# A change to a kernel

A Trainium2 kernel in raw Bass. Each change is traced through the code before it is run; then its result is given, and at the end why.

## The inputs

From the reference program:

~~~python
D_MODEL = 2048
BATCH = 1
SEQ = 256
DEPTH = 1
DEC_BATCH = 8
DEC_SEQ = 8
PAST_LEN = 256
PAGE_SIZE = 128
GLA_HEADS = 4
GLA_DK = 128
GLA_DV = 256
GLA_KW = GLA_HEADS * GLA_DK
GLA_VW = GLA_HEADS * GLA_DV
GLA_RANK = 16
GLA_TAU = 16.0
GLA_CHUNK = 64
FOX_HEADS = 8
FOX_DH = 128
FOX_W = FOX_HEADS * FOX_DH
FOX_BLOCK = 128
D_FF = ((8 * D_MODEL + 3 * 256 - 1) // (3 * 256)) * 256
EPS = 1e-6
IN_SPLITS = (GLA_KW, GLA_KW, GLA_VW, GLA_VW, GLA_RANK, FOX_W, FOX_W, FOX_W, FOX_HEADS, D_MODEL, D_MODEL)
D_IN = 2 * GLA_KW + 2 * GLA_VW + GLA_RANK + 3 * FOX_W + FOX_HEADS + 2 * D_MODEL
kernel_name = 'gla_fox_parallel_hybrid_step'
_drawn_inputs = setup_inputs
def setup_inputs(seed: int = 0) -> dict:
    key = jax.random.key(seed)
    ks = jax.random.split(key, 24)
    f32 = jnp.float32
    n_pages = PAST_LEN // PAGE_SIZE
    n_pool = (DEC_BATCH * n_pages * 5) // 4
    nrm = lambda k, shape, scale: jax.random.normal(k, shape, f32) * scale
    gain = lambda k, shape: 1.0 + 0.02 * jax.random.normal(k, shape, f32)
    page_table = jax.random.permutation(ks[6], n_pool)[: DEC_BATCH * n_pages].reshape(DEC_BATCH, n_pages).astype(jnp.int32)
    return {
        'x_prompt': nrm(ks[0], (BATCH, SEQ, D_MODEL), 1.0),
        'x_sample': nrm(ks[1], (DEC_BATCH, DEC_SEQ, D_MODEL), 1.0),
        'cache_k': nrm(ks[2], (DEPTH, n_pool, PAGE_SIZE, FOX_HEADS, FOX_DH), 1.0),
        'cache_v': nrm(ks[3], (DEPTH, n_pool, PAGE_SIZE, FOX_HEADS, FOX_DH), 1.0),
        'cache_lf': jax.nn.log_sigmoid(2.0 + jax.random.normal(ks[4], (DEPTH, n_pool, PAGE_SIZE, FOX_HEADS), f32)),
        'state_gla': nrm(ks[5], (DEPTH, DEC_BATCH, GLA_HEADS, GLA_DK, GLA_DV), 0.5),
        'page_table': page_table,
        'g_attn': gain(ks[7], (DEPTH, D_MODEL)),
        'w_in': nrm(ks[8], (DEPTH, D_MODEL, D_IN), D_MODEL ** -0.5),
        'w_gla_a2': nrm(ks[9], (DEPTH, GLA_RANK, GLA_KW), GLA_RANK ** -0.5),
        'b_gla_a': nrm(ks[10], (DEPTH, GLA_KW), 0.1),
        'b_fox_f': 2.0 + nrm(ks[11], (DEPTH, FOX_HEADS), 0.1),
        'g_gla_norm': gain(ks[12], (DEPTH, GLA_VW)),
        'w_pa': nrm(ks[13], (DEPTH, GLA_VW, D_MODEL), GLA_VW ** -0.5),
        'w_pb': nrm(ks[14], (DEPTH, FOX_W, D_MODEL), FOX_W ** -0.5),
        'w_o': nrm(ks[15], (DEPTH, D_MODEL, D_MODEL), D_MODEL ** -0.5),
        'g_ffn': gain(ks[16], (DEPTH, D_MODEL)),
        'w_gate': nrm(ks[17], (DEPTH, D_MODEL, D_FF), D_MODEL ** -0.5),
        'w_up': nrm(ks[18], (DEPTH, D_MODEL, D_FF), D_MODEL ** -0.5),
        'w_down': nrm(ks[19], (DEPTH, D_FF, D_MODEL), D_FF ** -0.5),
        'g_final': gain(ks[20], (D_MODEL,)),
    }
def setup_inputs(seed=0):
    import zlib
    import numpy as np
    out = dict(_drawn_inputs(seed))
    spreads = {}
    factors = {'g_gla_norm': 8.0, 'g_ffn': 4.158, 'g_final': 8.266, 'cache_lf': 3.441}
    for name, (base, spread) in spreads.items():
        noise = np.random.default_rng([zlib.crc32(name.encode()), seed]).standard_normal(out[name].shape)
        drawn = base * np.exp(spread * noise) if base else spread * noise
        out[name] = __import__('jax').numpy.asarray(drawn.astype(out[name].dtype))
    for name, factor in factors.items():
        out[name] = (out[name] * factor).astype(out[name].dtype)
    return out
~~~

## The kernel

This version passes the check below. Parts that the changes do not touch are left out, as marked.

~~~python
from contextlib import ExitStack
import numpy as np
import concourse.bass as bass
from concourse import mybir
F32 = mybir.dt.float32
F32R = mybir.dt.float32r
I32 = mybir.dt.int32
I8 = mybir.dt.int8
ALU = mybir.AluOpType
ACT = mybir.ActivationFunctionType
AX = mybir.AxisListType.X
ds = bass.ds
P = 128
EPS = 1e-6
NEVER = -3.0e38
SLOTS = 4
LEAD = 2
UNIT = 8
D, SEQ, NB, NT = 2048, 256, 8, 8
SAMPLE = NB * NT
T = SEQ + SAMPLE
GH, DK, DV = 4, 128, 256
FH, DH = 8, 128
PAGE, PAGES, POOL = 128, 2, 20
RANK = 16
KT = D // P
VT = DV // P
CH = 64
NC = SEQ // CH
CHUNKS, CT = 4, 11
# ... lines 31 to 44 left out
TURNS, JOBS = GH, 20
# ... lines 46 to 52 left out
J_PROJECT = 1
J_MERGE = J_PROJECT + TURNS * JOBS
J_OUT = J_MERGE + 2 * KT
J_FFN = J_OUT + KT
J_CHUNK = 2 * CT + KT
# ... lines 58 to 71 stand in the diff
fox_qk_done fox_v_turned fox_logits_done fox_max_ready fox_tok_copies fox_exp_ready fox_probs_ready
fox_max_s_ready fox_probs_turned fox_probs_t_ready fox_exp_s_ready fox_norm_s_ready fox_probs_s_turned
# ... lines 74 to 85 left out
def hybrid_step(nc, xT, cache_kT, cache_v, cache_lf, state_gla, page_table, gains_in, w_gla_a2, w_narrow, w_project,
                w_merge, w_out, w_gate_up, w_down_a, w_down_b, yT, state_prompt, state_sample, kT, vT, lfT):
    with ExitStack() as ctx:
# ... lines 89 to 93 left out
        a_high = sb("a_high", [P, KT, T], F32R)
        a_low = sb("a_low", [P, KT, T], F32R)
        b_high = sb("b_high", [P, KT, T], F32R)
        b_low = sb("b_low", [P, KT, T], F32R)
        gates = sb("gates", [P, 2 * KT, T])
        fox_qkv = sb("fox_qkv", [P, 2, 3, T])
        rstd_x = sb("rstd_x", [P, T])
        aux = sb("aux", [P, T])
# ... lines 102 to 106 left out
        def part(at, *shape, rows=P, start=0):
            n = 1
            for s in shape:
                n *= s
            v = area[start:start + rows, at:at + n]
            if len(shape) == 2:
                v = v.rearrange("p (a b) -> p a b", a=shape[0])
            return v
# ... lines 115 to 129 stand in the diff
        states_s = part(2048, NB, DV)
        decay = part(4096, T)
# ... lines 132 to 144 left out
        probs_s = part(5248, 2, 5 * SAMPLE)
        o_s = part(5248, 2, DH)
        own_st = part(5504, 2, P, rows=SAMPLE)
# ... lines 148 to 162 stand in the diff
        rtmp = part(960, T)
# ... lines 164 to 169 left out
        ones = sb("ones", [P, P])
        causal = sb("causal", [P, P])
        causal_s = sb("causal_s", [P, 2, SAMPLE])
# ... lines 173 to 178 left out
        gains = sb("gains", [P, 61])
        pages = sb("pages", [1, NB * PAGES], I32)
        c_tok = sb("c_tok", [P, 4, FH])
# ... lines 182 to 184 left out
        def bank(b, a=0, n=512, rows=P):
            return psum[0:rows, b, a:a + n]
        def bank3(b, a, m, n, rows=P):
            return psum[0:rows, b, a:a + m * n].rearrange("p (m n) -> p m n", m=m)
# ... lines 189 to 196 left out
        on = {name: ctx.enter_context(nc.semaphore(name)) for name in SIGNALS}
# ... lines 198 to 200 left out
        def _(sp):
# ... lines 202 to 216 left out
            sp.wait_ge(on["pages_landed"], 16)
            page = []
            for n in range(NB * PAGES):
                page.append(ds(sp.value_load(pages[0:1, n:n + 1], min_val=0, max_val=POOL - 1), 1))
                if n == NB:
                    load(SLOTS, w_project[SLOTS - U_PROJECT])
            for i in range(TURNS):
                for s in range(TURN_UNITS):
# ... lines 225 to 230 stand in the diff
                                         ).then_inc(on["lf_past_landed"], 16)
                    if s == 5:
                        sp.wait_ge(on["fox_pv_done"], 2 * i)
                        sp.dma_start(states_s, state_gla[:, i, :, :].rearrange("b k v -> k b v")
                                     ).then_inc(on["states_landed"], 16)
                    for j, at in enumerate((22, 30)):
                        if at <= s < at + 2:
                            if s == at and j == 0:
                                sp.wait_ge(on["gla_inter_done"], i + 1)
                                sp.wait_ge(on["gla_squares"], 4 * (i + 1))
# ... lines 241 to 277 left out
            for g in range(0, 4, 2):
                sp.wait_ge(on[f"y_ready_{g}"], 1)
                sp.dma_start(yT[:, 4 * g:4 * g + 4, :], gates[:, 8 * g + 4:8 * g + 8, :]).then_inc(on["y_stored"], 16)
            sp.wait_ge(on["y_stored"], 64)
        @block.gpsimd
        def _(pool):
            steps = [0]
            def link(instruction):
                steps[0] += 1
                instruction.then_inc(on["pool_steps"], 1)
                pool.wait_ge(on["pool_steps"], steps[0])
            pool.memset(ones[:, :], 1.0).then_inc(on["ones_ready"], 1)
# ... lines 290 to 301 stand in the diff
            link(pool.affine_select(out=keep_p[0:CH, :], in_=keep_p[0:CH, :], compare_op=ALU.is_ge,
                                    fill=0.0, base=0, pattern=[[1, CH]], channel_multiplier=-1))
            for rows, at in ((P, CH + 32), (CH, 0)):
                keep = keep_s[0:rows, :]
                link(pool.memset(keep, 1.0))
                link(pool.affine_select(out=keep, in_=keep, compare_op=ALU.is_ge, fill=0.0, base=-at,
                                        pattern=[[-NT, 4], [0, NT]], channel_multiplier=1))
                link(pool.affine_select(out=keep, in_=keep, compare_op=ALU.is_ge, fill=0.0, base=at,
                                        pattern=[[1, 32]], channel_multiplier=-1))
            link(pool.memset(own_four[:, :, :], 1.0))
# ... lines 312 to 323 stand in the diff
                link(pool.affine_select(out=causal_t, in_=causal_t, compare_op=ALU.is_ge,
# ... lines 325 to 341 stand in the diff
                    pool.wait_ge(on["fox_qk_done"], head)
                for at in (0, SAMPLE):
                    rows = slice(at, at + SAMPLE)
                    of_batches = ident[rows, rows].rearrange("p (a j h) -> p a j h", a=2, h=FH)[:, :, :, head:head + 1]
                    link(pool.tensor_copy(batch_rows[rows, :, :].rearrange("p a (j x) -> p a j x", j=4),
                                          of_batches.to_broadcast([SAMPLE, 2, 4, 32])))
                pool.sem_inc(on["batch_rows_ready"], 1)
            pool.wait_ge(on["lf_stored"], 16)
# ... lines 350 to 354 left out
        def _(act):
            steps = [0]
            def link(instruction):
                steps[0] += 1
                instruction.then_inc(on["scalar_steps"], 1)
                act.wait_ge(on["scalar_steps"], steps[0])
# ... lines 361 to 368 left out
            def softplus(e, z, name):
# ... lines 370 to 398 stand in the diff
                if s in (11, 12):
# ... lines 400 to 462 left out
            def merged_high(m):
                act.wait_ge(on["merged_ready"], m + 1)
                act.activation(a_high[:, m, :], gates[:, tile_a(m), :], ACT.Copy).then_inc(on["merged_high_ready"], 1)
            def scaled_high(m):
# ... lines 467 to 469 left out
                act.activation(square, gates[:, tile_a(m), :], ACT.Square).then_inc(on["square_ready"], 1)
            def y_feature(m):
                act.wait_ge(on["resid_final"], m + 1)
                act.activation(square, gates[:, tile_a(m), :], ACT.Square).then_inc(on["y_square_ready"], 1)
                act.activation(gates[:, tile_b(m), :], gates[:, tile_a(m), :], ACT.Copy,
# ... lines 475 to 481 stand in the diff
                act.wait_ge(on[f"x_landed_{c}"], 16)
# ... lines 483 to 494 stand in the diff
                    if i == 0:
# ... lines 496 to 540 left out
        def _(dve):
            steps = [0]
            def link(instruction):
                steps[0] += 1
                instruction.then_inc(on["vector_steps"], 1)
                dve.wait_ge(on["vector_steps"], steps[0])
            def prepare(u):
# ... lines 548 to 551 left out
                dve.tensor_tensor(low[:, u % SLOTS, 0:n], raw[:, u % SLOTS, 0:n], high[:, u % SLOTS, 0:n].bitcast(F32),
                                  ALU.subtract).then_inc(on["low_ready"], 1)
# ... lines 554 to 558 left out
            def log_sigmoid(z, e):
# ... lines 560 to 566 stand in the diff
                    last = dve.scalar_tensor_tensor(out=q_dec, in0=out, scalar=DK ** -0.5, in1=q_dec if i else rstd_x[:, :],
                                                    op0=ALU.mult, op1=ALU.mult)
                elif k == K:
                    dve.tensor_tensor(k_inv, out, k_inv, ALU.mult)
                    last = dve.tensor_tensor(k_end_f, out, k_end_f, ALU.mult)
                elif k in (R0, R1):
                    link(dve.tensor_tensor(silu_r[:, k - R0, :], out, rstd_x[:, :], ALU.mult))
                    dve.sem_inc(on["r_ready"], 1)
                    dve.sem_inc(on["jobs_read"], 1)
                    return
                elif k < GATES:
                    j, n = (k - FOX) // 3, (k - FOX) % 3
                    if i:
                        dve.wait_ge(on[f"kv_stored_{j}"], 32 * i)
                    if n == 0:
                        last = dve.scalar_tensor_tensor(out=fox_qkv[:, j, n, :], in0=out, scalar=DH ** -0.5, in1=rstd_x[:, :],
                                                        op0=ALU.mult, op1=ALU.mult)
                    else:
                        last = dve.tensor_tensor(fox_qkv[:, j, n, :], out, rstd_x[:, :], ALU.mult)
                else:
# ... lines 587 to 593 stand in the diff
                    dve.wait_ge(on["x_rstd_rough"], 1)
                    refine(rstd_x[:, :], mean_x, tmp_x)
# ... lines 596 to 611 stand in the diff
                    dve.wait_ge(on["constants_ready"], 1)
# ... lines 613 to 648 stand in the diff
                return dve.scalar_tensor_tensor(out=states_s[:, b, :], in0=states_s[:, b, :], scalar=decay[:, end:end + 1],
                                                in1=bank(2 + 2 * (b % 4 // 2) + b // 4, (b % 2) * DV, DV), op0=ALU.mult, op1=ALU.add)
            def silu(i, j):
# ... lines 652 to 655 left out
                link(dve.scalar_tensor_tensor(out=silu_r[:, j, :], in0=silu_r[:, j, :],
# ... lines 657 to 663 stand in the diff
                    for a, n, t in ((0, NC, CH), (SEQ, NB, NT)):
                        bv = b[:, a:a + n * t].rearrange("p (c t) -> p c t", t=t)
                        link(dve.tensor_tensor(k_end_f[:, a:a + n * t].rearrange("p (c t) -> p c t", t=t),
                                               bv[:, :, t - 1:t].to_broadcast([P, n, t]), bv, ALU.subtract))
                    dve.sem_inc(on["to_end_ready"], 1)
# ... lines 669 to 719 left out
                if s == 20:
                    dve.wait_ge(on["gla_turned_back"], i + 1)
                    dve.tensor_tensor(silu_r[:, :, 0:SEQ], silu_r[:, :, 0:SEQ], psum[:, 6:8, SEQ:2 * SEQ], ALU.mult)
                    for a in range(2):
                        for j in range(VT):
                            of_half = silu_r[:, j, SEQ + 32 * a:SEQ + 32 * a + 32].rearrange("p (b t) -> p b t", t=NT)
                            last = dve.tensor_tensor(of_half, of_half, bank(6 + j, P * a, 160).rearrange("p (b y) -> p b y", y=40)[:, :, 0:NT],
# ... lines 727 to 733 left out
            def fox(i, j, step):
                head = 2 * i + j
                if step == 0:
                    dve.wait_ge(on["gla_low_ready"], i + 1)
                    dve.wait_ge(on["fox_qk_done"], head + 1)
                    for a in range(2):
                        c = c_tok[:, 2 + a, head:head + 1]
                        dve.tensor_scalar(probs_s[:, a, 0:2 * P], bank(4 + a, 0, 2 * P), c, None, ALU.add)
                        last = dve.scalar_tensor_tensor(out=probs_s[:, a, 2 * P:], in0=bank(4 + a, 2 * P, SAMPLE), scalar=c,
# ... lines 743 to 782 left out
                dve.tensor_tensor(a, bank((J_MERGE + m) % 2, 0, T), a, ALU.mult).then_inc(on["jobs_read"], 1)
# ... lines 784 to 788 left out
                dve.sem_inc(on["jobs_read"], 1)
# ... lines 790 to 800 left out
                dve.sem_inc(on["jobs_read"], 1)
# ... lines 802 to 813 left out
            def down_read(c, m, final):
# ... lines 815 to 817 left out
                dve.sem_inc(on["jobs_read"], 1)
                if final:
                    dve.sem_inc(on["resid_final"], 1)
# ... lines 821 to 826 left out
            for c in range(8):
                for k in (2 * c, 2 * c + 1):
                    dve.wait_ge(on["x_high_ready"], k + 1)
# ... lines 830 to 854 stand in the diff
                        fox(i, j, s - at)
# ... lines 856 to 897 left out
                        dve.sem_inc(on["jobs_read"], 1)
# ... lines 899 to 903 left out
                        dve.sem_inc(on["jobs_read"], 1)
# ... lines 905 to 927 left out
        def _(pe):
            def multiply(u, k0, x_high, x_low, b, first, last, ready=None, between=None):
                pe.wait_ge(on["low_ready"], u + 1)
                tiles = tiles_of(u)
                for n in range(tiles):
                    k = k0 + n
                    if ready:
                        ready(k)
                    w_high = high[:, u % SLOTS, n * P:(n + 1) * P]
                    w_low = low[:, u % SLOTS, n * P:(n + 1) * P]
                    pe.matmul(bank(b, 0, T), w_high, x_high[:, k, :], start=first and n == 0, stop=False, skip_group_check=True)
                    pe.matmul(bank(b, 0, T), w_high, x_low[:, k, :], start=False, stop=False, skip_group_check=True)
                    done = pe.matmul(bank(b, 0, T), w_low, x_high[:, k, :], start=False, stop=last and n == tiles - 1,
                                     skip_group_check=True)
                    if n == tiles - 1:
                        done.then_inc(on["units_multiplied"], 1)
                    if between:
                        between(n)
            def turn(out, in_, rows, at=0):
                return pe.transpose(out, in_, ident[at:at + rows, at:at + rows])
# ... lines 948 to 986 stand in the diff
                    pe.wait_ge(on["jobs_read"], J_PROJECT + JOBS * i + K + 1)
# ... lines 988 to 1028 left out
                if s == 15 and n == 2:
# ... lines 1030 to 1035 left out
                    for m in range(2):
                        for r in range(4):
                            rows = slice(32 * r, 32 * r + 32)
# ... lines 1039 to 1049 left out
            def fox(i, j, step, n):
# ... lines 1051 to 1064 left out
                if step == -1 and n == 1:
                    pe.wait_ge(on["keys_landed"], 16 * NB * PAGES * (head + 1))
                    for a in range(2):
# ... lines 1068 to 1071 left out
                        for r in range(4):
                            last = add(psum[32 * r:32 * r + 32, 4 + a, 2 * P:2 * P + SAMPLE], q[:, SEQ + 32 * a:SEQ + 32 * a + 32],
                                       k[:, SEQ:T], stop=r == 3)
                    last.then_inc(on["fox_qk_done"], 1)
# ... lines 1076 to 1081 stand in the diff
                            pe.wait_ge(on["fox_probs_st_ready"], 2 * head)
                    if n < 3:
                        rows = P if n < 2 else SAMPLE
# ... lines 1085 to 1121 left out
                if step == 4 and n == 1:
                    pe.wait_ge(on["values_landed"], 16 * NB * PAGES * (head + 1))
                    for a in range(2):
                        for g in range(PAGES):
                            for r in range(4):
                                last = add(psum[32 * r:32 * r + 32, 4 + a, 0:DH], probs_st[:, PAGES * a + g, 32 * r:32 * r + 32],
                                           values[:, PAGES * (4 * a + r) + g, :], stop=g == 1 and r == 3)
                    last.then_inc(on["fox_spv_done"], 1)
                if step == 5:
# ... lines 1131 to 1136 stand in the diff
                    if n == 1:
                        add(bank(3, P, P), v_tok[:, 0, :], probs_t[:, 1, :], start=True)
# ... lines 1139 to 1152 left out
            for c in range(KT // 2):
                for u, b in ((2 * (c // 4), 6), (2 * (c // 4) + 1, J_PROJECT % 2)):
                    pe.wait_ge(on["low_ready"], u + 1)
                    for k in (2 * c, 2 * c + 1):
                        pe.wait_ge(on["x_low_ready"], k + 1)
# ... lines 1158 to 1163 left out
                        if n == UNIT - 1:
                            done.then_inc(on["units_multiplied"], 1)
            for i in range(TURNS):
# ... lines 1167 to 1175 stand in the diff
                    pe.wait_ge(on["fox_out_read"], FH)
            pe.wait_ge(on["gla_low_ready"], TURNS)
            for m in range(2 * KT):
                job = J_MERGE + m
                pe.wait_ge(on["jobs_read"], job - 1)
# ... lines 1181 to 1186 left out
            for s in range(2 * KT):
                job = J_OUT + s // 2
# ... lines 1189 to 1198 left out
            for c in range(CHUNKS):
                for s in range(4 * CT):
                    job = J_FFN + J_CHUNK * c + s // 2
# ... lines 1202 to 1207 left out
                for m in range(KT):
                    job = J_FFN + J_CHUNK * c + 2 * CT + m
# ... lines 1210 to 1223 left out
def _lay_out(inputs):
# ... lines 1225 to 1243 left out
    gains = np.zeros((P, 61), np.float32)
# ... lines 1245 to 1266 left out
def kernel(**inputs):
# ... lines 1268 to 1280 left out
    def prompt(t, *shape):
# ... lines 1282 to 1287 left out
~~~

## The check

Each version is built for the chip and then run in the instruction-level simulator with its race detector on. The run must end, and the outputs must be finite and agree with the reference within bounds. A version can fail by a data race, a semaphore race, a deadlock, NaN or inf, wrong values, a read of memory that it has not written, or a refusal by the build. The simulator fills memory that was never written with NaN and refuses most reads of bytes that still belong to an earlier tile.

## Change 1, to the kernel above

~~~diff
--- before.py
+++ after.py
@@ -58,14 +58,18 @@
 V0, V1, Q, K, R0, R1, FOX, GATES = 0, 1, 2, 3, 4, 5, 6, 12
 G_ATTN, G_FFN, G_FINAL, G_GLA, B_GLA, B_FOX = 0, KT, 2 * KT, 3 * KT, 3 * KT + GH * VT, 3 * KT + GH * VT + GH
 FOX_AT = (21, 31)
+FIRST_BANK = {J_PROJECT + Q: 3, J_PROJECT + K: 4}
+FIRST_READ = {J_PROJECT + Q: 0, J_PROJECT + K: 0, J_PROJECT + R0: 2, J_PROJECT + R1: 3}
+def bank_of(job):
+    return FIRST_BANK.get(job, job % 2)
 SIGNALS = """
 weights_landed_0 weights_landed_1 weights_landed_2 weights_landed_3 pages_landed gains_landed a2_landed lf_past_landed
 x_landed_0 x_landed_1 x_landed_2 x_landed_3 x_landed_4 x_landed_5 x_landed_6 x_landed_7
 x_back_0 x_back_1 x_back_2 x_back_3 states_landed keys_landed values_landed
 state_prompt_stored state_sample_stored kv_stored_0 kv_stored_1 lf_stored y_stored
 high_ready low_ready units_multiplied jobs_read vector_steps scalar_steps pool_steps
-ones_ready ident_ready constants_ready scan_ready x_high_ready x_low_ready x_squared x_summed x_sum_spread x_mean_ready x_rstd_rough
-z_row_ready e_row_ready lf_rows_ready ga1_ready a2_multiplied z_all_ready e_all_ready c_rows_ready c_turned bias_done causal_turned head_rows_ready bias_ready batch_rows_ready
+ones_ready ident_ready constants_ready scan_ready x_high_ready x_low_ready x_squared x_summed x_summed_pool x_sum_spread x_mean_ready x_rstd_rough
+z_row_ready e_row_ready lf_rows_ready ga1_ready a2_multiplied a2_read causal_read z_all_ready e_all_ready c_rows_ready bias_done head_rows_ready bias_ready batch_rows_ready
 to_end_ready decay_ready gla_turned gla_v_ready gla_attn_ready gla_states_done gla_intra_done gla_sample_done
 gla_states_ready gla_states_s_ready gla_o_done gla_inter_done r_ready swish_exp_ready gla_squares
 gla_mean_ready gla_rstd_rough gla_o_scaled gla_turned_back gla_out_ready gla_high_ready gla_low_ready gla_k_own_ready attn_zeroed own_rows_ready
@@ -115,15 +119,15 @@
         x_raw = gates[:, 0:KT, :]
         decay_all = gates[:, 24:28, :]
         gla_v = gates[:, 28:32, :].rearrange("p a b -> p (a b)")[:, 0:3 * DV].rearrange("p (c v) -> p c v", c=3)
-        squares_x = gates[:, 16:20, :].rearrange("p (c a) b -> p c (a b)", c=2)
-        sum_x = gates[:, 20:22, :].rearrange("p a b -> p (a b)")
+        squares_x = gates[:, 16:32, :].rearrange("p (c a) b -> p c (a b)", c=8)
         mean_x, tmp_x = gates[:, 16, :], gates[:, 17, :]
         z_all, e_all = gates[:, 16:20, :], gates[:, 20:24, :]
         scan_gla = gates[:, 8, :]
-        z_row, e_row, lf_rows = (gates[0:FH, 28 + n, :] for n in range(3))
+        z_row, e_row, lf_rows = (gates[0:FH, 25 + n, :] for n in range(3))
+        c_rows = gates[64:64 + FH, 27, :]
+        spare = gates[:, 9:16, :].rearrange("p a b -> p (a b)")
         attn_p = aux[:, 0:2 * CH].rearrange("p (c t) -> p c t", c=2)
         attn_s = aux[:, 2 * CH:2 * CH + P]
-        c_rows = aux[64:64 + FH, :]
         k_tok = part(0, 2, DK)
         k_own = part(256, 2, DK)
         states = part(1024, NC, DV)
@@ -148,15 +152,15 @@
         probs_st = part(5888, 2 * PAGES, P)
         bias_s = b_high[:, KT - 1, :]
         bias_p = b_low[:, KT - 1, 0:SEQ]
-        scan_fox = part(320, T, rows=FH)
-        ga1 = part(640, T, rows=RANK, start=32)
-        w_a2 = part(960, GH * DK, rows=RANK, start=32)
-        lf_past = part(1472, PAGES, NB * FH)
-        later = part(1600, P)
-        causal_t = part(1728, SAMPLE, rows=SAMPLE)
-        causal_four = part(0, 2, P, rows=SAMPLE)
-        minus_head = part(256, NB * FH)
-        c_four = part(1792, 2, P, rows=FH, start=64)
+        scan_fox = spare[0:FH, 0:T]
+        lf_past = spare[:, 320:448].rearrange("p (g n) -> p g n", g=PAGES)
+        later = spare[:, 448:576]
+        causal_t = spare[0:SAMPLE, 576:640]
+        causal_four = spare[0:SAMPLE, 640:896].rearrange("p (a n) -> p a n", a=2)
+        minus_head = spare[:, 896:960]
+        c_four = spare[64:64 + FH, 960:1216].rearrange("p (a n) -> p a n", a=2)
+        w_a2 = spare[32:32 + RANK, 1216:1728]
+        ga1 = spare[32:32 + RANK, 1728:2048]
         square = part(0, T)
         sum_sq = part(320, T)
         rstd = part(640, T)
@@ -225,6 +229,9 @@
                     u = U_PROJECT + TURN_UNITS * i + s
                     if u > SLOTS:
                         load(u, w_project[u - U_PROJECT])
+                    if i == 0 and s == 6:
+                        sp.wait_ge(on["x_sum_spread"], 1)
+                        sp.wait_ge(on["x_low_ready"], KT)
                     if i == 0 and 6 <= s < 10:
                         for n in range(4 * (s - 6), 4 * (s - 6) + 4):
                             sp.dma_start(lf_past[:, n % PAGES, FH * (n // PAGES):FH * (n // PAGES) + FH], cache_lf[page[n], :, :].rearrange("o k h -> (o k) h")
@@ -290,12 +297,7 @@
             link(pool.memset(ident[:, :], 0.0))
             pool.affine_select(out=ident[:, :], in_=ident[:, :], compare_op=ALU.not_equal, fill=1.0, base=0,
                                pattern=[[-1, P]], channel_multiplier=1).then_inc(on["ident_ready"], 1)
-            link(pool.memset(scan_fox, 1.0))
-            link(pool.memset(scan_fox[:, 0:1], 0.0))
-            link(pool.memset(scan_fox[:, SEQ:T].rearrange("p (c t) -> p c t", t=NT)[:, :, 0:1], 0.0))
-            pool.wait_ge(on["ones_ready"], 1)
-            link(pool.affine_select(out=later, in_=ones[:, :], compare_op=ALU.is_gt, fill=0.0, base=0,
-                                    pattern=[[-1, P]], channel_multiplier=1))
+            pool.memset(aux[:, 0:2 * CH + P], 0.0).then_inc(on["attn_zeroed"], 1)
             link(pool.memset(keep_p[:, :], 1.0))
             link(pool.affine_select(out=keep_p[:, :], in_=keep_p[:, :], compare_op=ALU.is_ge,
                                     fill=0.0, base=CH, pattern=[[1, CH]], channel_multiplier=-1))
@@ -312,12 +314,28 @@
             for base, pattern, mult in ((0, [[-NT, 2], [-80, 2], [-32, 2]], 1), (NT - 1, [[NT, 2], [80, 2], [32, 2]], -1)):
                 link(pool.affine_select(out=own_four[:, :, :], in_=own_four[:, :, :], compare_op=ALU.is_ge,
                                         fill=0.0, base=base, pattern=pattern, channel_multiplier=mult))
+            link(pool.memset(causal[:, :], 0.0))
+            link(pool.affine_select(out=causal[:, :], in_=causal[:, :], compare_op=ALU.is_ge, fill=NEVER,
+                                    base=0, pattern=[[-1, P]], channel_multiplier=1))
+            for c in (2, 4, 6):
+                pool.wait_ge(on["x_squared"], c + 1)
+                link(pool.tensor_tensor(squares_x[:, 0, :], squares_x[:, 0, :], squares_x[:, c, :], ALU.add))
+            pool.sem_inc(on["x_summed_pool"], 1)
+            pool.wait_ge(on["x_low_ready"], KT)
+            pool.wait_ge(on["x_squared"], KT // 2)
+            link(pool.memset(scan_gla, 1.0))
+            link(pool.memset(scan_gla[:, 0:SEQ].rearrange("p (c t) -> p c t", t=CH)[:, :, 0:1], 0.0))
+            pool.memset(scan_gla[:, SEQ:T].rearrange("p (c t) -> p c t", t=NT)[:, :, 0:1], 0.0
+                        ).then_inc(on["scan_ready"], 1)
+            link(pool.memset(scan_fox, 1.0))
+            link(pool.memset(scan_fox[:, 0:1], 0.0))
+            link(pool.memset(scan_fox[:, SEQ:T].rearrange("p (c t) -> p c t", t=NT)[:, :, 0:1], 0.0))
+            pool.wait_ge(on["ones_ready"], 1)
+            link(pool.affine_select(out=later, in_=ones[:, :], compare_op=ALU.is_gt, fill=0.0, base=0,
+                                    pattern=[[-1, P]], channel_multiplier=1))
             link(pool.memset(minus_head, 0.0))
             link(pool.affine_select(out=minus_head, in_=minus_head, compare_op=ALU.not_equal,
                                     fill=-1.0, base=-64, pattern=[[0, NB], [-1, FH]], channel_multiplier=1))
-            link(pool.memset(causal[:, :], 0.0))
-            link(pool.affine_select(out=causal[:, :], in_=causal[:, :], compare_op=ALU.is_ge, fill=NEVER,
-                                    base=0, pattern=[[-1, P]], channel_multiplier=1))
             link(pool.memset(causal_t, 0.0))
             for base, pattern, mult in ((0, [[-NT, NB], [0, NT]], 1), (NT - 1, [[NT, NB], [0, NT]], -1),
                                         (0, [[1, SAMPLE]], -1)):
@@ -325,17 +343,8 @@
                                         fill=NEVER, base=base, pattern=pattern, channel_multiplier=mult))
             link(pool.tensor_copy(causal_four.rearrange("p a (r x) -> p a r x", r=4), four_times(causal_t)))
             pool.sem_inc(on["constants_ready"], 1)
-            pool.wait_ge(on["x_low_ready"], KT)
-            pool.wait_ge(on["x_squared"], KT // 2)
-            link(pool.memset(scan_gla, 1.0))
-            link(pool.memset(scan_gla[:, 0:SEQ].rearrange("p (c t) -> p c t", t=CH)[:, :, 0:1], 0.0))
-            pool.memset(scan_gla[:, SEQ:T].rearrange("p (c t) -> p c t", t=NT)[:, :, 0:1], 0.0
-                        ).then_inc(on["scan_ready"], 1)
             pool.wait_ge(on["lf_rows_ready"], 1)
             pool.dma_start(lfT[:, :], lf_rows).then_inc(on["lf_stored"], 16)
-            pool.wait_ge(on["c_turned"], 1)
-            pool.wait_ge(on["bias_done"], 1)
-            pool.memset(aux[:, 0:2 * CH + P], 0.0).then_inc(on["attn_zeroed"], 1)
             pool.wait_ge(on["scan_ready"], 1)
             for head in range(FH):
                 if head:
@@ -370,29 +379,38 @@
                 link(act.activation(e, z, ACT.Abs))
                 link(act.activation(e, e, ACT.Exp, scale=-1.0))
                 act.activation(e, e, ACT.Ln, bias=1.0).then_inc(on[name], 1)
+            def square_x(c):
+                act.activation(squares_x[:, c, :], x_raw[:, 2 * c:2 * c + 2, :].rearrange("p a b -> p (a b)"), ACT.Square
+                               ).then_inc(on["x_squared"], 1)
             def first_turn(s):
-                if s == 2:
+                if s < 2:
+                    for c in ((2, 3, 4), (5, 6, 7))[s]:
+                        square_x(c)
+                if s == 3:
+                    act.wait_ge(on["x_low_ready"], KT)
+                    act.wait_ge(on["x_squared"], KT // 2)
+                    act.dma_start(w_a2, w_gla_a2[:, :]).then_inc(on["a2_landed"], 16)
+                if s == 4:
                     act.wait_ge(on["x_mean_ready"], 1)
                     link(act.activation(rstd_x[:, :], mean_x, ACT.Ln))
                     act.activation(rstd_x[:, :], rstd_x[:, :], ACT.Exp, scale=-0.5).then_inc(on["x_rstd_rough"], 1)
-                if s == 3:
+                if s == 6:
+                    act.wait_ge(on["z_all_ready"], 1)
+                    softplus(e_all[:, 0, :], z_all[:, 0, :], "e_all_ready")
+                if s == 9:
                     act.wait_ge(on["z_row_ready"], 1)
                     softplus(e_row, z_row, "e_row_ready")
-                if s == 4:
-                    act.wait_ge(on["z_all_ready"], 1)
-                    softplus(e_all[:, 0, :], z_all[:, 0, :], "e_all_ready")
-                if s == 8:
+                if s == 26:
                     act.wait_ge(on["z_all_ready"], 2)
                     softplus(e_all[:, 1:4, :], z_all[:, 1:4, :], "e_all_ready")
             def gla(i, s):
-                if s == (5 if i == 0 else 0):
+                if s == (7 if i == 0 else 0):
                     act.wait_ge(on["to_end_ready"], i + 1)
                     act.activation(decay, decay_all[:, i, :], ACT.Exp, scale=1.0 / 16).then_inc(on["decay_ready"], 1)
                     act.activation(k_inv, decay_all[:, i, :], ACT.Exp, scale=-1.0 / 16).then_inc(on["decay_ready"], 1)
                     act.activation(k_end_f, k_end_f, ACT.Exp, scale=1.0 / 16).then_inc(on["decay_ready"], 1)
                 if s == 10:
                     act.wait_ge(on["gla_turned"], i + 1)
-                    act.wait_ge(on["lf_stored"], 16)
                     act.activation(gla_v[:, 0:2, :], bank3(2, 0, 2, DV), ACT.Copy).then_inc(on["gla_v_ready"], 1)
                     act.activation(gla_v[:, 2, :], bank(3, 0, DV), ACT.Copy).then_inc(on["gla_v_ready"], 1)
                     act.activation(k_tok, bank3(5, 0, 2, DK), ACT.Copy).then_inc(on["gla_v_ready"], 1)
@@ -475,7 +493,6 @@
                                scale=gains[:, G_FINAL + m:G_FINAL + m + 1]).then_inc(on["y_feat_ready"], 1)
             act.preload_act_table_set("natural_log_exp_and_others")
             act.dma_start(gains[:, :], gains_in[:, :]).then_inc(on["gains_landed"], 16)
-            act.dma_start(w_a2, w_gla_a2[:, :]).then_inc(on["a2_landed"], 16)
             prepare(0)
             act.wait_ge(on["gains_landed"], 16)
             for c in range(8):
@@ -483,12 +500,10 @@
                 for k in (2 * c, 2 * c + 1):
                     act.activation(a_high[:, k, :], x_raw[:, k, :], ACT.Copy, scale=gains[:, G_ATTN + k:G_ATTN + k + 1]
                                    ).then_inc(on["x_high_ready"], 1)
-                if c >= 2:
-                    act.wait_ge(on["x_summed"], max(1, c - 2))
-                act.activation(squares_x[:, c % 2, :], x_raw[:, 2 * c:2 * c + 2, :].rearrange("p a b -> p (a b)"), ACT.Square
-                               ).then_inc(on["x_squared"], 1)
                 if c in (0, 3, 4):
                     prepare(1 + (0, 3, 4).index(c))
+            square_x(0)
+            square_x(1)
             for i in range(TURNS):
                 for s in range(TURN_UNITS):
                     prepare(U_PROJECT + TURN_UNITS * i + s + LEAD)
@@ -560,7 +575,7 @@
                 return dve.scalar_tensor_tensor(out=z, in0=z, scalar=0.0, in1=e, op0=ALU.min, op1=ALU.subtract)
             def job_read(i, k):
                 dve.wait_ge(on["units_multiplied"], U_PROJECT + TURN_UNITS * i + 2 * k + 2)
-                out = bank((J_PROJECT + JOBS * i + k) % 2, 0, T)
+                out = bank(bank_of(J_PROJECT + JOBS * i + k), 0, T)
                 if k in (V0, V1):
                     last = dve.tensor_tensor(v_f[:, k - V0, :], out, rstd_x[:, :], ALU.mult)
                 elif k == Q:
@@ -587,7 +602,13 @@
                     last = dve.tensor_tensor(gates[:, 8 * i + k - GATES, :], out, rstd_x[:, :], ALU.mult)
                 last.then_inc(on["jobs_read"], 1)
             def first_turn(s):
-                if s == 2:
+                if s < 2:
+                    for c in ((3,), (5, 7))[s]:
+                        dve.wait_ge(on["x_squared"], c + 1)
+                        link(dve.tensor_tensor(squares_x[:, 1, :], squares_x[:, 1, :], squares_x[:, c, :], ALU.add))
+                    if s == 1:
+                        dve.sem_inc(on["x_summed"], 1)
+                if s == 4:
                     dve.wait_ge(on["x_sum_spread"], 1)
                     link(dve.tensor_scalar(mean_x, bank(7, 0, T), 1.0 / D, EPS, ALU.mult, ALU.add))
                     dve.sem_inc(on["x_mean_ready"], 1)
@@ -596,16 +617,21 @@
                     dve.wait_ge(on["units_multiplied"], 3)
                     dve.tensor_tensor(ga1, psum[32:32 + RANK, 6, 0:T], rstd_x[32:32 + RANK, :], ALU.mult
                                       ).then_inc(on["ga1_ready"], 1)
+                    dve.sem_inc(on["jobs_read"], 1)
+                if s == 6:
+                    dve.wait_ge(on["a2_multiplied"], 1)
+                    dve.tensor_scalar(z_all[:, 0, :], bank(2, 0, T), gains[:, B_GLA:B_GLA + 1], None, ALU.add
+                                      ).then_inc(on["z_all_ready"], 1)
+                if s == 7:
+                    dve.wait_ge(on["e_all_ready"], 1)
+                    dve.wait_ge(on["scan_ready"], 1)
+                    link(log_sigmoid(z_all[:, 0, :], e_all[:, 0, :]))
+                    link(dve.tensor_tensor_scan(decay_all[:, 0, :], scan_gla, z_all[:, 0, :], 0.0, ALU.mult, ALU.add))
+                if s == 9:
                     link(dve.tensor_tensor(z_row, bank(6, 0, T, FH), rstd_x[0:FH, :], ALU.mult))
-                    dve.sem_inc(on["jobs_read"], 1)
                     link(dve.tensor_scalar(z_row, z_row, gains[0:FH, B_FOX:B_FOX + 1], None, ALU.add))
                     dve.sem_inc(on["z_row_ready"], 1)
-                if s == 4:
-                    for h in range(GH):
-                        dve.wait_ge(on["a2_multiplied"], h + 1)
-                        last = dve.tensor_scalar(z_all[:, h, :], bank(2 + h, 0, T), gains[:, B_GLA + h:B_GLA + h + 1], None, ALU.add)
-                        if h in (0, 3):
-                            last.then_inc(on["z_all_ready"], 1)
+                if s == 12:
                     dve.wait_ge(on["e_row_ready"], 1)
                     link(dve.scalar_tensor_tensor(out=lf_rows, in0=z_row, scalar=0.0, in1=e_row, op0=ALU.min, op1=ALU.subtract))
                     dve.sem_inc(on["lf_rows_ready"], 1)
@@ -613,36 +639,36 @@
                     link(dve.tensor_tensor_scan(c_rows, scan_fox, lf_rows, 0.0, ALU.mult, ALU.add))
                     dve.tensor_copy(c_four.rearrange("p a (r x) -> p a r x", r=4), four_times(c_rows[:, SEQ:T])
                                     ).then_inc(on["c_rows_ready"], 1)
-                if s == 5:
-                    dve.wait_ge(on["e_all_ready"], 1)
-                    dve.wait_ge(on["scan_ready"], 1)
-                    link(log_sigmoid(z_all[:, 0, :], e_all[:, 0, :]))
-                    link(dve.tensor_tensor_scan(decay_all[:, 0, :], scan_gla, z_all[:, 0, :], 0.0, ALU.mult, ALU.add))
-                if s == 7:
-                    dve.wait_ge(on["c_turned"], 1)
-                    dve.tensor_copy(c_tok[:, :, :], bank3(2, 0, 4, FH))
+                if s == 19:
                     dve.wait_ge(on["ident_ready"], 1)
                     dve.tensor_tensor(head_rows[:, :], ident[:, 0:FH], ident[:, SAMPLE:SAMPLE + FH], ALU.add
                                       ).then_inc(on["head_rows_ready"], 1)
-                    dve.wait_ge(on["causal_turned"], 1)
-                    dve.tensor_copy(causal_s[:, :, :], bank3(5, 0, 2, SAMPLE))
                     dve.wait_ge(on["bias_done"], 1)
-                    own, prompt = bank(6, 0, SAMPLE, SAMPLE), bank(6, SAMPLE, SEQ, SAMPLE)
+                    own, prompt, past = bank(3, 0, SAMPLE, SAMPLE), bank(3, SAMPLE, SEQ, SAMPLE), bank(2, 256, SEQ, SAMPLE)
                     dve.tensor_copy(bias_s[0:SAMPLE, SEQ:T], own)
+                    dve.tensor_copy(bias_s[0:SAMPLE, 0:SEQ], past)
                     link(dve.tensor_copy(bias_p[0:SAMPLE, :], prompt))
                     dve.tensor_tensor(bias_s[SAMPLE:P, SEQ:T], own, bias_s[0:SAMPLE, SEQ:T].bitcast(F32), ALU.subtract)
-                    dve.tensor_tensor(bias_p[SAMPLE:P, :], prompt, bias_p[0:SAMPLE, :].bitcast(F32), ALU.subtract)
-                if s == 9:
-                    dve.wait_ge(on["bias_done"], 2)
-                    past = bank(7, 0, SEQ, SAMPLE)
-                    link(dve.tensor_copy(bias_s[0:SAMPLE, 0:SEQ], past))
-                    dve.tensor_tensor(bias_s[SAMPLE:P, 0:SEQ], past, bias_s[0:SAMPLE, 0:SEQ].bitcast(F32), ALU.subtract
+                    dve.tensor_tensor(bias_s[SAMPLE:P, 0:SEQ], past, bias_s[0:SAMPLE, 0:SEQ].bitcast(F32), ALU.subtract)
+                    dve.tensor_tensor(bias_p[SAMPLE:P, :], prompt, bias_p[0:SAMPLE, :].bitcast(F32), ALU.subtract
                                       ).then_inc(on["bias_ready"], 1)
+                    dve.tensor_copy(c_tok[:, :, :], bank3(2, 0, 4, FH))
+                    dve.tensor_copy(causal_s[:, :, :], bank3(2, 128, 2, SAMPLE)).then_inc(on["causal_read"], 1)
+                if s in (23, 24, 25):
+                    h = s - 22
+                    dve.wait_ge(on["a2_multiplied"], h + 1)
+                    last = dve.tensor_scalar(z_all[:, h, :], bank(3, 0, T), gains[:, B_GLA + h:B_GLA + h + 1], None, ALU.add)
+                    last.then_inc(on["a2_read"], 1)
+                    if h == 3:
+                        dve.wait_ge(on["a2_read"], 3)
+                        dve.sem_inc(on["z_all_ready"], 1)
                 if s == 27:
                     dve.wait_ge(on["e_all_ready"], 2)
                     link(log_sigmoid(z_all[:, 1:4, :], e_all[:, 1:4, :]))
                 if s in (28, 29, 37):
                     h = 1 + (28, 29, 37).index(s)
+                    if h == 3:
+                        dve.wait_ge(on["lf_stored"], 16)
                     link(dve.tensor_tensor_scan(decay_all[:, h, :], scan_gla, z_all[:, h, :], 0.0, ALU.mult, ALU.add))
             def sample_state(b):
                 end = SEQ + b * NT + NT - 1
@@ -657,7 +683,7 @@
                                               scalar=gains[:, G_GLA + 2 * i + j:G_GLA + 2 * i + j + 1],
                                               in1=e, op0=ALU.mult, op1=ALU.mult))
             def gla(i, s):
-                if s == (5 if i == 0 else 0):
+                if s == (7 if i == 0 else 0):
                     if i:
                         dve.wait_ge(on["fox_pv_done"], 2 * i)
                     b = decay_all[:, i, :]
@@ -830,25 +856,22 @@
                     dve.scalar_tensor_tensor(out=a_low[:, k, :], in0=x_raw[:, k, :], scalar=gains[:, G_ATTN + k:G_ATTN + k + 1],
                                              in1=a_high[:, k, :].bitcast(F32), op0=ALU.mult, op1=ALU.subtract
                                              ).then_inc(on["x_low_ready"], 1)
-                dve.wait_ge(on["x_squared"], c + 1)
-                if c == 1:
-                    link(dve.tensor_tensor(sum_x, squares_x[:, 0, :], squares_x[:, 1, :], ALU.add))
-                    dve.sem_inc(on["x_summed"], 1)
-                if c > 1:
-                    link(dve.tensor_tensor(sum_x, sum_x, squares_x[:, c % 2, :], ALU.add))
-                    dve.sem_inc(on["x_summed"], 1)
                 if c in (0, 3, 4):
                     prepare(1 + (0, 3, 4).index(c))
             for i in range(TURNS):
                 for s in range(TURN_UNITS):
+                    if i == 0 and s == 8:
+                        job_read(0, K)
                     prepare(U_PROJECT + TURN_UNITS * i + s + LEAD)
                     if s == 0 and i > 0:
                         job_read(i - 1, JOBS - 1)
-                    if i == 0 and s == 2:
+                    if i == 0 and s == 4:
                         first_turn(s)
-                    if s >= 2 and s % 2 == 0:
+                        job_read(0, V0)
+                        job_read(0, V1)
+                    elif s >= 2 and s % 2 == 0 and (i or s not in (2, 8)):
                         job_read(i, s // 2 - 1)
-                    if i == 0 and s > 2:
+                    if i == 0 and s != 4:
                         first_turn(s)
                     gla(i, s)
                     for j, at in enumerate(FOX_AT):
@@ -948,39 +971,42 @@
             def add(out, lhsT, rhs, start=False, stop=False):
                 return pe.matmul(out, lhsT, rhs, start=start, stop=stop, skip_group_check=True)
             def first_turn(s, n):
-                if s == 2 and n == 0:
+                if s == 4 and n == 0:
                     pe.wait_ge(on["ones_ready"], 1)
-                    pe.wait_ge(on["x_summed"], 7)
-                    add(bank(7, 0, T), ones[:, :], sum_x[:, 0:T], start=True)
-                    add(bank(7, 0, T), ones[:, :], sum_x[:, T:2 * T], stop=True).then_inc(on["x_sum_spread"], 1)
-                if s == 4 and n < GH:
-                    h = n
+                    pe.wait_ge(on["x_summed"], 1)
+                    pe.wait_ge(on["x_summed_pool"], 1)
+                    for c in range(2):
+                        for t in range(2):
+                            last = add(bank(7, 0, T), ones[:, :], squares_x[:, c, t * T:(t + 1) * T], start=c + t == 0, stop=c + t == 2)
+                    last.then_inc(on["x_sum_spread"], 1)
+                if (s, n) in ((5, 4), (22, 4), (23, 4), (24, 4)):
+                    h = (5, 22, 23, 24).index(s)
                     if h == 0:
                         pe.wait_ge(on["a2_landed"], 16)
                         pe.wait_ge(on["ga1_ready"], 1)
-                    pe.matmul(bank(2 + h, 0, T), w_a2[:, h * DK:(h + 1) * DK], ga1, start=True, stop=True
+                    elif h == 1:
+                        pe.wait_ge(on["bias_ready"], 1)
+                    else:
+                        pe.wait_ge(on["a2_read"], h - 1)
+                    pe.matmul(bank(3 if h else 2, 0, T), w_a2[:, h * DK:(h + 1) * DK], ga1, start=True, stop=True
                               ).then_inc(on["a2_multiplied"], 1)
-                if s == 6 and n == 0:
+                if s == 18 and n == 4:
                     pe.wait_ge(on["ident_ready"], 1)
                     pe.wait_ge(on["c_rows_ready"], 1)
+                    pe.wait_ge(on["gla_states_s_ready"], 1)
+                    pe.wait_ge(on["lf_past_landed"], 16 * NB * PAGES)
                     for k in range(2):
                         turn(bank(2, FH * k, FH), c_rows[:, k * P:(k + 1) * P], FH, 64)
                     for a in range(2):
-                        last = turn(bank(2, FH * (2 + a), FH), c_four[:, a, :], FH, 64)
-                    last.then_inc(on["c_turned"], 1)
-                if s == 6 and n == 2:
-                    pe.wait_ge(on["constants_ready"], 1)
+                        turn(bank(2, FH * (2 + a), FH), c_four[:, a, :], FH, 64)
                     for a in range(2):
-                        last = turn(bank(5, SAMPLE * a, SAMPLE), causal_four[:, a, :], SAMPLE)
-                    last.then_inc(on["causal_turned"], 1)
+                        turn(bank(2, 128 + SAMPLE * a, SAMPLE), causal_four[:, a, :], SAMPLE)
                     minus = minus_head[64:64 + FH, :]
-                    add(bank(6, 0, SAMPLE, SAMPLE), minus, c_rows[:, SEQ:T], start=True)
-                    add(bank(6, SAMPLE, SEQ, SAMPLE), minus, c_rows[:, 0:SEQ], stop=True).then_inc(on["bias_done"], 1)
-                if s == 8 and n == 2:
-                    pe.wait_ge(on["lf_past_landed"], 16 * NB * PAGES)
-                    add(bank(7, 0, P, SAMPLE), lf_past[:, 0, :], later, start=True)
-                    add(bank(7, 0, P, SAMPLE), lf_past[:, 1, :], ones[:, :])
-                    add(bank(7, P, P, SAMPLE), lf_past[:, 1, :], later, stop=True).then_inc(on["bias_done"], 1)
+                    add(bank(3, 0, SAMPLE, SAMPLE), minus, c_rows[:, SEQ:T], start=True)
+                    add(bank(3, SAMPLE, SEQ, SAMPLE), minus, c_rows[:, 0:SEQ], stop=True)
+                    add(bank(2, 256, P, SAMPLE), lf_past[:, 0, :], later, start=True)
+                    add(bank(2, 256, P, SAMPLE), lf_past[:, 1, :], ones[:, :])
+                    add(bank(2, 256 + P, P, SAMPLE), lf_past[:, 1, :], later, stop=True).then_inc(on["bias_done"], 1)
             def gla(i, s, n):
                 if s == 9 and n == 1:
                     pe.wait_ge(on["ident_ready"], 1)
@@ -1076,6 +1102,8 @@
                 if step == 0:
                     if n == 0:
                         pe.wait_ge(on["jobs_read"], J_PROJECT + JOBS * i + FOX + 3 * j + 3)
+                        if head == 0:
+                            pe.wait_ge(on["causal_read"], 1)
                         if j == 0:
                             pe.wait_ge(on["gla_states_s_ready"], i + 1)
                         else:
@@ -1131,6 +1159,8 @@
                     if n == 0:
                         pe.wait_ge(on["fox_probs_t_ready"], head + 1)
                         pe.wait_ge(on["fox_tok_copies"], 2 * head + 2)
+                        if head == 0:
+                            pe.wait_ge(on["a2_read"], 3)
                         if j == 1:
                             pe.wait_ge(on["fox_out_read"], head)
                         add(bank(3, 0, P), v_tok[:, 0, :], probs_t[:, 0, :], start=True, stop=True)
@@ -1167,9 +1197,9 @@
                 for s in range(2 if i == 0 else 0, TURN_UNITS):
                     u = U_PROJECT + TURN_UNITS * i + s
                     job = J_PROJECT + JOBS * i + s // 2
-                    if s % 2 == 0 and job > J_PROJECT + 1:
-                        pe.wait_ge(on["jobs_read"], job - 1)
-                    multiply(u, (s % 2) * UNIT, a_high, a_low, job % 2, s % 2 == 0, s % 2 == 1,
+                    if s % 2 == 0 and FIRST_READ.get(job, job - 1) and job > J_PROJECT + 1:
+                        pe.wait_ge(on["jobs_read"], FIRST_READ.get(job, job - 1))
+                    multiply(u, (s % 2) * UNIT, a_high, a_low, bank_of(job), s % 2 == 0, s % 2 == 1,
                              between=lambda n: project_between(i, s, n))
             def fox_ready(k):
                 if k == KT - 1:
~~~

### Trace

1. The hunks, in diff order.
   - `FIRST_BANK`, `FIRST_READ`, `bank_of`: jobs 3 (Q) and 4 (K) go to PSUM banks 3 and 4.
   - Signals: `x_summed_pool`, `a2_read`, `causal_read` added; `c_turned`, `causal_turned` dropped.
   - Views: `squares_x` becomes tiles 16..31 of `gates`; z/e/lf rows move to tiles 25..27; `c_rows` to tile 27, partitions 64..71; `spare` is tiles 9..15.
   - The constants, `lf_past`, `w_a2` and `ga1` move from `area` to `spare`.
   - SP: two waits before the `lf_past` loads.
   - Pool: `aux` zeroed early, three square sums, constants later.
   - ACT: squares in the first turn, `w_a2` DMA at s=3, softplus times changed.
   - DVE: sums, `first_turn` rescheduled, bias from banks 2 and 3, V0/V1 read at s=4, K read before `prepare` at s=8.
   - PE: spread at s=4, gate matmuls at s=5,22,23,24, bias group at s=18, two fox waits, new job banks and waits.

2. Space inside `spare`: 7×320 = 2240 columns. The ranges are 0-320, 320-448, 448-576, 576-640, 640-896, 896-960, 960-1216, 1216-1728 and 1728-2048. They are disjoint and fit. `w_a2` has 4×128 = 512 columns at partitions 32..47, as `ga1` has. `c_four` and `minus_head[64:64 + FH]` stay at partition 64 beside `c_rows`.

3. Does anything overwrite `x_raw` tiles 9..15 while they are read? The readers are ACT's high copies, ACT's squares and DVE's low parts. Pool waits `x_low_ready` KT and `x_squared` 8 before `scan_gla`, `scan_fox` and the rest. ACT waits both before the `w_a2` DMA. SP waits `x_sum_spread` and `x_low_ready`; the spread follows both sums, hence all squares. `ga1` is written by DVE after `x_sum_spread`. DVE waits `x_high_ready` for each low part, so the high copies precede too. Closed.

4. The sums. `square_x` runs c=0,1 before the turns, 2,3,4 at s=0, 5,6,7 at s=1. Pool adds c=2,4,6 into slot 0 after counts 3,5,7; DVE adds 3,5,7 into slot 1 after counts 4,6,8. Each add is linked, and the increments follow the links. PE waits both, then adds four matmuls in bank 7: start at (0,0), stop at (1,1), since c+t==2 only there. All eight squares enter once. Slots do not overlap between engines.

5. Early deadlock? SP issues unit 8 at s=6 before its new waits. PE's spread at s=4 runs inside unit 6, prepared at s=2. DVE reaches s=4 after `prepare(8)`, which needs unit 4 multiplied. `x_mean_ready` and `x_rstd_rough` pair with ACT s=4, also after `prepare(8)`. V1's read needs `units_multiplied` 6, units 4 and 5, finished before PE's s=4. PE (5,4) needs `a2_landed` (ACT s=3) and `ga1_ready` (DVE s=4). No cycle.

6. Job counts. DVE's increments: 1 narrow, 2 V0, 3 V1, 4 Q (s=6), 5 K (s=8), 6 R0, 7 R1. Job 3 in bank 3 and job 4 in bank 4 wait for nothing; no earlier printed job used those banks. Job 5 reuses V0's bank 1 and waits 2; job 6 reuses V1's bank 0 and waits 3; job 7 reuses bank 1 and waits 6, which R0 makes. Correct. `if s % 2 == 0 and FIRST_READ.get(...)` skips only the zeros.

7. The narrow `sem_inc(on["jobs_read"], 1)` now has no link after `ga1`. Can it fire early and satisfy a wait wrongly? The first printed wait is for 2, and V0's increment is still needed for it. V0 is issued after that `sem_inc`, so 2 still means V0 is read. `z_row` still reads bank 6 later, at s=9, so bank 6 is not free at count 1. No printed PE write to bank 6 occurs in that interval; the gla lines before s=15 are left out. PE's gla transposes are after the wait for K+1 = 5, which protects banks 3 and 4, and their printed outputs are banks 2, 3 and 5.

8. `z_all`, `decay_all`. Tile 16 holds square slot 0, then `mean_x`, then `z_all[0]`; DVE waits for spread and for ACT's rough result first. `e_all[0]` is tile 20, old squares c=2, read by Pool before the spread. At s=7 DVE waits `e_all_ready` and `scan_ready`, scans, then issues `to_end_ready`. ACT's exponentials also move to s=7. K is read at s=8. Where DVE waits for `decay_ready` is left out; the printed lines give the chain DVE s=7, ACT s=7, DVE s=8 with no contradiction.

9. DVE formerly waited `constants_ready` at s=4, which also covered the `keep_p`, `keep_s` and `own_four` masks. It now waits there only at s=12. Does a mask read near s=10 lose its order? Pool's linked mask writes all precede its `scan_ready`, and DVE waits `scan_ready` at s=7. Closed by that line.

10. Rows in tiles 25..27. `z_row` is written at s=9, `lf_rows` and `c_rows` at s=12. `gla_v` starts at tile 28, so removing ACT's `lf_stored` wait at s=10 is sound. `decay_all` h=1,2 overwrite tiles 25, 26 at s=28, 29, after `e_row` is consumed. h=3 overwrites tile 27 at s=37: the DMA is covered by `lf_stored` 16, PE's reads of `c_rows` by `bias_done` at DVE s=19. Closed. `aux` no longer holds `c_rows`, so the early memset needs no wait on the bias.

11. PE s=18. Banks 2 and 3 were read by `sample_state`; `gla_states_s_ready` orders that. Bank 2 gets tokens at 0-32, masks at 128-256, past bias at 256-512. `start=True` at column 256 clears bits over the bank, and the Trainium skill's PSUM page says the data stay. The second matmul adds to the first on 256-384; the third meets clear bits on 384-512 and overwrites. Bank 3 works the same way. `later`, `minus_head` and `causal_four` reach PE through `constants_ready`, then `c_rows_ready`.

12. DVE s=19 copies high parts, links, then subtracts; the linked copy is last of three in a FIFO engine, so all are complete. `bias_ready` follows the last bank 3 read, and PE h=1 waits it before writing bank 3. `causal_read` follows the last bank 2 read, and fox head 0 waits it. `c_tok` becomes a scalar operand at s=21. The Trainium skill's VectorE page warns that a bare DVE read after write can be stale; many DVE operations and the `gla_low_ready` wait stand between.

13. Gate heads 1..3: PE at (22,4), (23,4), (24,4) waits `bias_ready`, `a2_read` 1, `a2_read` 2. DVE reads at s=23, 24, 25. DVE s=24 needs units 24, 25 (PE s=22, 23), already issued, and `first_turn` precedes `fox` there. No cycle in printed lines. Fox step 5 is s=26 and waits `a2_read` 3 before bank 3. Whether fox steps 0 to 4 touch bank 3 is in left-out lines. `z_all_ready` becomes 2 only after all three reads; ACT waits it at s=26, DVE uses the result at s=27.

14. Weighing: every moved buffer has an ordering wait, the job counts agree, and no cycle appears. The riskiest new access is the bank 3 reuse at s=22 to 24, closed by `bias_ready`, the `a2_read` waits and the wait before `add(bank(3, 0, P)`. What remains is left-out bank use in gla and fox and the unseen `decay_ready` wait. The forecast is that the version passes.

Verdict before the run: it passes the check (chance of passing: 80 in 100).

### Result

The version passed the check. It also gave the right result on a Trainium2 chip.

## Why change 1 passed

A near version failed with a data race:

~~~text
RaceCondition: Single-core race (core 0)
WRITE(gates) without proper synchronization with prior op READ(gates) that updates lf_stored to 16, but this WRITE only waited on lf_stored >= 0. The prior op is SDMA packets on SWDGE queue 0 (qPoolDynamic) engines 0,1,2,3,4,5,6,7 (#0 on engine 0).
Prior Instruction I-2694 :  PL DMACopy wait:S[lf_rows_ready]>=1 out=[dt.float32@out_5_set:[[320, 8], [1, 320]]] in=[dt.float32@gates_set+8640:[[10240, 8], [1, 320]]] queue=qPoolDynamic mode=Copy oob_is_err=True cce_op=AluOpType.bypass single_packet=False ant_dge_precooked=False  update:S[lf_stored]+=16
[cut]
~~~

From that version to this one:

~~~diff
--- before.py
+++ after.py
@@ -668,4 +668,6 @@
                 if s in (28, 29, 37):
                     h = 1 + (28, 29, 37).index(s)
+                    if h == 3:
+                        dve.wait_ge(on["lf_stored"], 16)
                     link(dve.tensor_tensor_scan(decay_all[:, h, :], scan_gla, z_all[:, h, :], 0.0, ALU.mult, ALU.add))
             def sample_state(b):
~~~

The place where the near version broke was tile 27 of `gates`. This change moves `lf_rows` there: `z_row, e_row, lf_rows` are `gates[0:FH, 25 + n, :]`, so `lf_rows` starts at 27 × 320 = 8640. The same tile is `decay_all[:, 3, :]`, since `decay_all` is `gates[:, 24:28, :]`. Pool's `pool.dma_start(lfT[:, :], lf_rows)` reads it, and DVE's h = 3 scan at s = 37 writes it.

The near version's message names that DMA, reading `gates_set+8640` over 8 partitions and raising `lf_stored` to 16, and a WRITE of `gates` that waited only on `lf_stored >= 0`. It does not print the writing instruction. The differing line points to the h = 3 scan: the passing version adds only `dve.wait_ge(on["lf_stored"], 16)` before it.

Before the change, `lf_rows` was tile 30, whose first 128 columns lie under `gla_v`. ACT's `act.wait_ge(on["lf_stored"], 16)` at s = 10 protected the DMA there. The change deletes that wait, and the new DVE wait takes over its task.

The deciding rule is the message's: the write must be ordered after the DMA's completion count. The Trainium skill's DMA page agrees that only the full 16 means that all data landed. `c_rows`, in the same tile at partitions 64 to 71, is covered separately by `bias_done` at s = 19.

The trace in hindsight. The forecast was right. Step 10 decided it: it places h = 3 in tile 27, names the DMA as a reader and closes it with `lf_stored` 16, which the near run confirms. Step 14 ranked the bank 3 reuse as riskier; no run shown removes its waits, so that ranking is not run. Steps 7, 8 and 13 rested on left-out lines: the gla code before s = 15, the `decay_ready` wait, and fox steps 0 to 4 on bank 3. The simulator pass with its race detector leaves no fault it reports there, and the chip gave the right result.

To carry over. When a buffer read by a DMA moves to another tile and its old completion wait is deleted, find every later writer of the buffer's bytes in the new tile and check that it is ordered after that DMA's full count of 16, by its own wait or through an engine that has waited.
